# A change to a kernel

A Trainium2 kernel in Tile for eight cores. Each change is traced through the code before it is run; then its result is given, and at the end why.

## The inputs

From the reference program:

~~~python
D_MODEL = 1024
BATCH = 1
SEQ = 1024
DEPTH = 1
CHUNK = 64
Q_BLOCK = 128
N_HEADS = 8
HEAD_DIM = 128
D_ATT = N_HEADS * HEAD_DIM
D_RNN = D_MODEL
N_RNN_BLOCKS = 8
RNN_BLOCK = D_RNN // N_RNN_BLOCKS
CONV_WIDTH = 4
RG_C = 8.0
D_FF = -(-8 * D_MODEL // (3 * 256)) * 256
D_PLE = 256
DN_ALPHA = float((2 * DEPTH) ** 0.25)
DN_BETA = float((8 * DEPTH) ** -0.25)
LN_EPS = 1e-5
COLS = [D_ATT, D_ATT, D_ATT, N_HEADS, D_RNN, D_RNN, D_MODEL, D_MODEL]
N_IN = sum(COLS)
SPLITS = list(np.cumsum(COLS)[:-1].tolist())
kernel_name = "hybrid_fox_rglru_deepnorm_encoder"
_first_inputs = setup_float32
~~~

The reference program's inputs, by name, type and shape, before any split over the cores:

~~~text
x: bfloat16 [1, 1024, 1024]
p: bfloat16 [1, 1, 1024, 256]
ln_in_g: bfloat16 [1024]
ln_in_b: bfloat16 [1024]
w_in: bfloat16 [1, 1024, 7176]
b_forget: bfloat16 [1, 8]
conv_w: bfloat16 [1, 4, 1024]
conv_b: bfloat16 [1, 1024]
rg_w_a: bfloat16 [1, 8, 128, 128]
rg_b_a: bfloat16 [1, 1024]
rg_w_x: bfloat16 [1, 8, 128, 128]
rg_b_x: bfloat16 [1, 1024]
rg_lambda: bfloat16 [1, 1024]
w_branch_att: bfloat16 [1, 1024, 1024]
w_branch_rnn: bfloat16 [1, 1024, 1024]
b_merge: bfloat16 [1, 2, 1024]
w_out: bfloat16 [1, 1024, 1024]
ln_mix_g: bfloat16 [1, 1024]
ln_mix_b: bfloat16 [1, 1024]
w_ffn_in: bfloat16 [1, 1024, 5632]
w_ffn_out: bfloat16 [1, 2816, 1024]
ln_ffn_g: bfloat16 [1, 1024]
ln_ffn_b: bfloat16 [1, 1024]
w_ple: bfloat16 [1, 256, 1024]
w_ple_gate: bfloat16 [1, 1024, 1024]
b_ple_gate: bfloat16 [1, 1024]
ln_ple_g: bfloat16 [1, 1024]
ln_ple_b: bfloat16 [1, 1024]
~~~

## The kernel

This version passes the check below. Parts that the changes do not touch are left out, as marked.

~~~python
import math
from concourse import mybir
import concourse.bass as bass
from concourse.libnrt import PhysicalAddress, get_dma_mask_from_physical, logical_to_physical_core_id
from concourse.masks import make_identity
BF = mybir.dt.bfloat16
F32 = mybir.dt.float32
ACT = mybir.ActivationFunctionType
ALU = mybir.AluOpType
AX = mybir.AxisListType
ALPHA = float(2 ** 0.25)
EPS = 1e-5
SCALE = 1.0 / math.sqrt(128.0)
NEG = -1.0e30
ORD = {mybir.EngineType.PE, mybir.EngineType.Activation, mybir.EngineType.DVE, mybir.EngineType.SP}
MESH = ("core_a", "core_b", "hbm")
def input_shard_spec():
    return {
        "x": (None, MESH, None),
        "p": (None, None, MESH, None),
        "b_forget": (None, MESH),
        "conv_w": (None, None, MESH),
# ... lines 23 to 31 left out
def _target(arm, r):
    base = arm.logical - arm.logical % 8
    phys = logical_to_physical_core_id(base + r, arm.pa.node_id)
    return (PhysicalAddress.from_phys(phys, node_id=arm.pa.node_id),
            get_dma_mask_from_physical(arm.pa.phys, phys))
def _mask_to(arm, src, dst):
    base = arm.logical - arm.logical % 8
    a, b = (logical_to_physical_core_id(base + r, arm.pa.node_id) for r in (src, dst))
    return get_dma_mask_from_physical(a, b)
def kernel(tc, ins, outs):
    nc = tc.nc
    out = outs[0]
    ins = {k: v[tuple(slice(None) for _ in v.shape)] for k, v in ins.items()}
    x = ins["x"]
    G = [list(range(8))]
    POOL = mybir.EngineType.Pool
    with tc.sbuf_pool(name="sb", bufs=1) as sb, tc.psum_pool(name="ps", bufs=1) as ps, tc.sbuf_pool(name="ov", bufs=1) as ov:
        def T(shape, dt, name, **kw):
            return sb.tile(shape, dt, name=name, **kw)
        def bank(dt=F32):
            return ps.tile([128, 512 if dt == F32 else 1024], dt, name="bk", tag="bk", bufs=8)
        def two():
            return [bank(), bank()]
        sm = bank
        H2 = (slice(0, 512), slice(512, 1024))
        def w2():
            return T([128, 1024], BF, "w2", tag="w2", bufs=14)
        def w16():
            return T([128, 8, 1024], BF, "w16", tag="w16", bufs=3)
        def half_bf():
            return T([128, 512], BF, "hb16", tag="hb16", bufs=14)
        def half_f():
            return T([128, 512], F32, "hf32", tag="hf32", bufs=5)
        def f32buf(i):
            return ov.tile([128, 1024], F32, name="fb%d" % i, offset=4096 * i)
        pid = nc.sync.partition_id()
        hid_ = pid % 2
        SYNC = mybir.DependencyInfo(mybir.DependencyClass.Sync, mybir.DependencyReason.DATA)
        def after(inst, earlier):
            tc.add_manual_dep(inst.ins, earlier.ins.name, SYNC, reason="pace loads")
        loads = []
        gate = []
        def ld(o, src, depth=3, **kw):
            i = nc.sync.dma_start(out=o, in_=src, **kw)
            if len(loads) >= depth:
                after(i, loads[-depth])
            for g in gate:
                after(i, g)
            gate.clear()
            loads.append(i)
        xr = w2()
# ... lines 83 to 96 left out
        def load_slice(nm, off):
            w = w2()[:].rearrange("p (k c) -> p k c", c=128)
            ld(w, w_in[:, :, bass.ds(pid * 128 + off, 128)])
            wst[nm] = w
# ... lines 101 to 106 left out
        def load_w16(src, k0, k1):
            w = w16()
            v = src.rearrange("(k p) n -> p k n", p=128)
            for k in range(k0, k1):
                ld(w[:, k - k0, :], v[:, k, :])
            return w
        fsrc = ins["w_ffn_in"][0].rearrange("(k p) n -> p k n", p=128)
        w_fi = []
        def load_fi(k):
            if k < 5:
                w = T([128, 2, 1408], BF, "w_fi%d" % k)
            else:
                w = ov.tile([128, 2, 1408], BF, name="w_fi%d" % k, offset=5632 * (k - 5))
            for g in range(2):
                ld(w[:, g, :], fsrc[:, k, bass.ds(hid_ * 1408 + 2816 * g, 1408)])
            w_fi.append(w)
        ident = T([128, 128], BF, "ident")
        make_identity(nc, ident[:])
        trif = T([128, 128], F32, "trif")
        nc.gpsimd.memset(trif[:], 1.0)
        nc.gpsimd.affine_select(out=trif[:], in_=trif[:], compare_op=ALU.is_ge, fill=0.0, base=0,
                                pattern=[[1, 128]], channel_multiplier=-1)
        mskq = T([128, 128], BF, "mskq")
        nc.gpsimd.memset(mskq[:], 0.0)
        nc.gpsimd.affine_select(out=mskq[:], in_=mskq[:], compare_op=ALU.is_ge, fill=NEG, base=0,
                                pattern=[[-1, 128]], channel_multiplier=1)
        mskk = T([128, 128], BF, "mskk")
        nc.gpsimd.memset(mskk[:], 0.0)
        nc.gpsimd.affine_select(out=mskk[:], in_=mskk[:], compare_op=ALU.is_ge, fill=NEG, base=0,
                                pattern=[[1, 128]], channel_multiplier=-1)
        tiny = T([128, 1], F32, "tiny")
        nc.vector.memset(tiny[:], 1.0e-37)
        lnh = T([128, 1], F32, "lnh")
        nc.vector.memset(lnh[:], math.log(0.5))
        mhalf = T([128, 1], F32, "mhalf")
        nc.gpsimd.memset(mhalf[:], -0.5)
        cmean = T([128, 2], BF, "cmean")
        nc.vector.memset(cmean[:, 0:1], 1.0 / 1024)
        nc.vector.memset(cmean[:, 1:2], -1.0 / 1024)
        epst = T([1, 1], F32, "epst")
        nc.vector.memset(epst[:], EPS / (ALPHA * ALPHA))
        ones = T([128, 128], BF, "ones")
        nc.vector.memset(ones[:], 1.0)
        onesf = T([128, 128], F32, "onesf")
        nc.vector.memset(onesf[:], 1.0)
        identf = T([64, 64], F32, "identf")
        nc.vector.tensor_copy(out=identf[:], in_=ident[0:64, 0:64])
        sel = T([16, 8], BF, "sel")
        nc.vector.tensor_tensor(out=sel[:], in0=ident[0:16, 0:8], in1=ident[0:16, 8:16], op=ALU.add)
        U = T([128, 8192], BF, "U")
        d_all = [U[:, 4096 * h:4096 * h + 4096].rearrange("p (r f) -> p r f", r=8) for h in range(2)]
        hA = U[:, 0:4096].rearrange("p (r f) -> p r f", r=8)
        hB = U[:, 4096:8192].rearrange("p (r f) -> p r f", r=8)
        rcv = [T([128, 8, 128], BF, "rcv%d" % i) for i in range(4)]
        vc = T([128, 16], F32, "vc")
        vcb = T([128, 10], F32, "vcb")
        vcc = T([128, 32], F32, "vcc")
        def columns(dst, v, n):
            vt = sm(BF)
            nc.tensor.transpose(vt[:, 0:n], v[:], ident[0:n, 0:n])
            return nc.vector.tensor_copy(out=dst[:], in_=vt[:, 0:n])
        columns(vc, vecA, 16)
        def row_stats(y, eps, name, p=slice(0, 128)):
            st = T([128, 2, 6], F32, name + "st")
            for c in range(2):
                nc.vector.bn_stats(out=st[p, c, :], in_=y[c])
            mv = T([128, 2], F32, name + "mv")
            nc.vector.bn_aggr(out=mv[p, :], in_=st[p, :, :].rearrange("p a b -> p (a b)"))
            ve = T([128, 1], F32, name + "ve")
            nc.vector.tensor_scalar(out=ve[p, :], in0=mv[p, 1:2], scalar1=eps, scalar2=None, op0=ALU.add)
            rs = T([128, 1], F32, name + "rs")
            nc.gpsimd.tensor_tensor(out=rs[p, :], in0=ve[p, :], in1=mhalf[p, :], op=ALU.pow)
            return mv, rs
        warm_src = T([128, 512], BF, "warm_src")
        nc.vector.memset(warm_src[:], 0.0)
        def warm(n):
            t = bank()
            for _ in range(n):
                nc.tensor.matmul(t[:], ident[:], warm_src[:], start=True, stop=True)
        def ln_transposed(n, vc, vg, vb, dst, sp=5):
            ta, tb = sm(BF), sm(BF)
            for k in range(8):
                t = ta if k < sp else tb
                o = (k if k < sp else k - sp) * 128
                nc.tensor.transpose(t[:, o:o + 128], n[:, k * 128:(k + 1) * 128], ident[:])
            for k in range(8):
                t = ta if k < sp else tb
                o = (k if k < sp else k - sp) * 128
                if k >= sp:
                    nc.scalar.activation(out=dst[:, k, :], in_=t[:, o:o + 128], func=ACT.Identity,
                                         bias=vc[:, vb + k:vb + k + 1], scale=vc[:, vg + k:vg + k + 1])
                else:
                    last = nc.vector.tensor_scalar(out=dst[:, k, :], in0=t[:, o:o + 128],
                                                   scalar1=vc[:, vg + k:vg + k + 1],
                                                   scalar2=vc[:, vb + k:vb + k + 1], op0=ALU.mult, op1=ALU.add)
            return last
        with tc.collective(replica_groups=G,
                           shared_outs=[U[:]] + [r[:] for r in rcv], sems=8) as cc, tc.manual_schedule(engines=ORD):
            mv0, rs0 = row_stats([xr[:, 0:512], xr[:, 512:1024]], EPS, "l0")
            n0 = w2()
            for c in range(2):
                nc.vector.tensor_scalar(out=n0[:, H2[c]], in0=xr[:, H2[c]], scalar1=mv0[:, 0:1], scalar2=rs0[:],
                                        op0=ALU.subtract, op1=ALU.mult)
            warm(2)
            h0T = T([128, 8, 128], BF, "h0T")
            lastev = ln_transposed(n0, vc, 0, 8, h0T, sp=4)
            after(columns(vcb, vecB, 10), lastev)
            warm(8)
            for i, h in enumerate((hA, hB)):
                cc.remote_dma_broadcast_einops(h, h0T[:, 4 * i:4 * i + 4, :].rearrange("p k s -> p (k s)"),
                                               remote_sem=cc.sems[i], repeat="R p f -> S p R f")
            gate.append(lastev)
            gate.append(cc.last_trigger)
            ld(wvf[:, :, 0:128], w_in[:, :, bass.ds(pid * 128 + 2048, 128)])
            ld(wvf[:, :, 128:129], w_in[:, :, bass.ds(pid + 3072, 1)], allow_slow_non_contiguous=True)
            load_slice("k", 1024)
            rgw = T([128, 2, 128], BF, "rgw")
            ld(rgw[:, 0, :], ins["rg_w_a"][0, 0])
            ld(rgw[:, 1, :], ins["rg_w_x"][0, 0])
            for nm, off in (("ry", 4104), ("ga", 5128), ("gb", 6152)):
                load_slice(nm, off)
# ... lines 228 to 234 left out
            for k in range(5):
                load_fi(k)
            cc.wait_inc(cc.sems[0], 16, acquire=[hA])
            cc.wait_inc(cc.sems[1], 16, acquire=[hB])
            def hs(k, blk):
                return (hA if k < 4 else hB)[:, blk, (k % 4) * 128:(k % 4 + 1) * 128]
            def hmov(k, half):
                return (hA if k < 4 else hB)[:, 4 * half:4 * half + 4, (k % 4) * 128:(k % 4 + 1) * 128]
# ... lines 243 to 255 left out
            def proj_mm(t, nm, half, k):
                nc.tensor.matmul(t[:], wst[nm][:, k, :], hmov(k, half), start=(k == 0), stop=(k == 7))
            def proj(nm):
                t = two()
                for half in range(2):
                    for k in range(8):
                        proj_mm(t[half], nm, half, k)
                return t
            fq = []
            def queue(nm):
                t = [None, None]
                for half in range(2):
                    for k in range(8):
                        fq.append((nm, t, half, k))
                return t
            def fill(n):
                for _ in range(min(n, len(fq))):
                    nm, t, half, k = fq.pop(0)
                    if k == 0:
                        t[half] = bank()
                    proj_mm(t[half], nm, half, k)
# ... lines 277 to 295 left out
            V = T([128, 8, 129], BF, "V")
# ... lines 297 to 374 left out
            def score_max(i):
                L = (i + 1) * 128
                for c in range(0, L, 512):
                    e = min(L, c + 512)
                    n = e - c
                    t = bank()
                    nc.tensor.matmul(t[:, 0:n], qT[:, i * 128:(i + 1) * 128], kT[:, c:e], start=True, stop=e < L)
                    if e == L:
                        nc.tensor.matmul(t[:, n - 128:n], ident[:], mskq[:], start=False, stop=True)
                    nc.vector.tensor_tensor_reduce(out=t[:, 0:n], in0=t[:, 0:n], in1=ncb[:, c:e], scale=1.0,
                                                   scalar=mpos[:, i:i + 1] if c else -3.0e38, op0=ALU.add, op1=ALU.max,
                                                   accum_out=mpos[:, i:i + 1])
            def max_split(half):
                ii = slice(4 * half, 4 * half + 4)
                nc.vector.tensor_scalar(out=mhl[:, ii, 0], in0=mpos[:, ii], scalar1=-1.0, scalar2=None, op0=ALU.mult)
                nc.vector.scalar_tensor_tensor(out=mhl[:, ii, 1], in0=mpos[:, ii], scalar=-1.0, in1=mhl[:, ii, 0],
                                               op0=ALU.mult, op1=ALU.subtract)
            def max_rows(half):
                tp = sm(BF)
                for i in range(4):
                    nc.tensor.transpose(tp[0:2, i * 128:(i + 1) * 128], mhl[:, 4 * half + i, :], ident[:])
                nc.vector.tensor_copy(out=mT[:, half * 512:(half + 1) * 512], in_=tp[0:2, 0:512])
            probs = {}
            def score_exp(half, j):
                q0 = max(j * 128, half * 512)
                n = (half + 1) * 512 - q0
                s = sm()
                pT = half_bf()
                nc.tensor.matmul(s[:, 0:n], kT[:, j * 128:(j + 1) * 128], qT[:, q0:q0 + n], start=True, stop=False)
                if j >= 4 * half:
                    nc.tensor.matmul(s[:, 0:128], ident[:], mskk[:], start=False, stop=False)
                nc.tensor.matmul(s[:, 0:n], ones[0:2, :], mT[:, q0:q0 + n], start=False, stop=True)
                nc.scalar.activation(out=pT[:, 0:n], in_=s[:, 0:n], func=ACT.Exp, bias=negc[:, j:j + 1], scale=SCALE)
                probs[half, j] = (pT, q0)
            def weigh(half):
                acc = two()
                for b in range(4):
                    qb = 4 * half + b
                    o = (b % 2) * 129
                    for j in range(qb + 1):
                        pT, q0 = probs[half, j]
                        nc.tensor.matmul(acc[b // 2][:, o:o + 129], pT[:, qb * 128 - q0:qb * 128 - q0 + 128], V[:, j, :],
                                         start=(j == 0), stop=(j == qb))
                return acc
            def normalise(acc):
                accv = [t[:, 0:258].rearrange("p (b c) -> p b c", c=129) for t in acc]
                rec = T([128, 2, 2], F32, "rec", bufs=2)
                an = half_bf()
                for h in range(2):
                    nc.vector.reciprocal(out=rec[:, h, :], in_=accv[h][:, :, 128])
                    nc.vector.tensor_tensor(out=an[:, h * 256:(h + 1) * 256].rearrange("p (b c) -> p b c", c=128),
                                            in0=accv[h][:, :, 0:128],
                                            in1=rec[:, h, :].rearrange("p (b o) -> p b o", o=1).broadcast_to([128, 2, 128]),
                                            op=ALU.mult)
                return an
            def flip(an, half):
                at = sm(BF)
                for b in range(4):
                    nc.tensor.transpose(at[:, b * 128:(b + 1) * 128], an[:, b * 128:(b + 1) * 128], ident[:])
                nc.vector.tensor_copy(out=att[:, half * 512:(half + 1) * 512], in_=at[:, 0:512])
            def a2a(i, src):
                cc.remote_dma_broadcast_einops(rcv[i][:], src[:].rearrange("p (b s) -> p b s", s=128),
                                               remote_sem=cc.sems[3 if i == 3 else 2], rearrange="R p S f -> S p R f")
            ry = queue("ry")
            ga = queue("ga")
            gb = queue("gb")
            for i in range(4):
                score_max(i)
            max_split(0)
            fill(4)
            score_max(4)
            score_max(5)
# ... lines 447 to 454 left out
            max_split(1)
            nc.vector.scalar_tensor_tensor(out=th[:], in0=a2[:], scalar=1.0, in1=th[:], op0=ALU.add, op1=ALU.mult)
            acc0 = weigh(0)
            fill(2)
# ... lines 459 to 476 left out
            hst = th
            nc.vector.tensor_tensor_scan(out=hst[:], data0=av[:], data1=ti[:], initial=0.0, op0=ALU.mult, op1=ALU.add)
            gl = w2()
            fill(14)
            for h in range(2):
                nc.scalar.activation(out=gl[:, H2[h]], in_=ry[h][:], func=ACT.Gelu_apprx_tanh)
            nc.vector.tensor_tensor(out=gl[:], in0=hst[:], in1=gl[:], op=ALU.mult)
            a2a(2, gl)
            fill(48)
            for i, t in enumerate((ga, gb)):
                g = w2()
                for h in range(2):
                    nc.scalar.activation(out=g[:, H2[h]], in_=t[h][:], func=ACT.Tanh, bias=hb[:, 2 + i:3 + i],
                                         scale=0.5)
                nc.vector.tensor_scalar(out=g[:], in0=g[:], scalar1=1.0, scalar2=0.5 / ALPHA, op0=ALU.add,
                                        op1=ALU.mult)
                a2a(i, g)
            for k in range(5, 8):
                load_fi(k)
            cc.wait_inc(cc.sems[3], 16, acquire=[rcv[3][:]])
            cc.wait_inc(cc.sems[2], 48, acquire=[r[:] for r in rcv[0:3]])
            w_ple = []
            for k in range(2):
                w = w2()
                ld(w[:], ins["w_ple"][0, k * 128:(k + 1) * 128, :])
                w_ple.append(w)
            prT = sm(BF)
            for k in range(2):
                nc.tensor.transpose(prT[:, k * 128:(k + 1) * 128], pr[:, k * 128:(k + 1) * 128], ident[:])
            pTs = T([128, 2, 128], BF, "pTs")
            nc.vector.tensor_scalar(out=pTs[:].rearrange("p k s -> p (k s)"), in0=prT[:, 0:256], scalar1=0.5 / ALPHA,
                                    scalar2=None, op0=ALU.mult)
            mT_ = w2()[:].rearrange("p (m s) -> p m s", s=128)
            columns(vcc, vecC, 32)
            wide = []
            for i in range(4):
                w = T([128, 8, 64], BF, "wide%d" % i)
                nc.vector.tensor_copy(out=w[:], in_=vcc[:, 8 * i:8 * i + 8].rearrange(
                    "p (k o) -> p k o", o=1).broadcast_to([128, 8, 64]))
                wide.append(w[:].rearrange("p k s -> p (k s)"))
            RS = (slice(0, 64), slice(64, 128))
            EPS2 = EPS / (ALPHA * ALPHA)
            def run(g, ns=None):
                left = ns
                for cost in g:
                    if left is not None:
                        left -= cost
                        if left <= 0:
                            return
            def run_all(g):
                for _ in g:
                    pass
            def chain(*gs):
                for g in gs:
                    yield from g
            m1 = [half_bf() for _ in range(2)]
            def branch(h, w, i, post):
                for c in range(2):
                    t = bank()
                    for m in range(4):
                        mm = 4 * c + m
                        for k in range(8):
                            nc.tensor.matmul(t[:, m * 64:(m + 1) * 64], w[:, k, mm * 128:(mm + 1) * 128],
                                             rcv[i][:, k, RS[h]], start=(k == 0), stop=(k == 7))
                            yield 33
                    post(h, c, t)
            def gated(i, c, h):
                return rcv[i][:, 4 * c:4 * c + 4, RS[h]]
            merged = [half_bf() for _ in range(2)]
            def q256(t, c):
                return t[:, c * 256:(c + 1) * 256]
            def as3(ap):
                return ap.rearrange("p (m s) -> p m s", s=64)
            def post_a(h, c, t):
                nc.vector.tensor_tensor(out=as3(q256(m1[h], c)), in0=as3(t[:, 0:256]), in1=gated(0, c, h), op=ALU.mult)
            def post_b(h, c, t):
                m2 = half_bf()
                nc.vector.tensor_tensor(out=as3(m2[:, 0:256]), in0=as3(t[:, 0:256]), in1=gated(1, c, h), op=ALU.mult)
                nc.vector.tensor_tensor(out=q256(merged[h], c), in0=q256(m1[h], c), in1=m2[:, 0:256], op=ALU.add)
            def project(h, banks):
                for c in range(2):
                    t = bank()
                    banks.append(t)
                    for m in range(4):
                        mm = 4 * c + m
                        for k in range(8):
                            nc.tensor.matmul(t[:, m * 64:(m + 1) * 64], w_o[:, k, mm * 128:(mm + 1) * 128],
                                             merged[h][:, k * 64:(k + 1) * 64], start=(k == 0), stop=(k == 7))
                            yield 33
            def norm_columns(banks, res, g, b, dst, filler, name, fills=(1100, 900, 700)):
                y, sq = half_bf(), half_bf()
                for c in range(2):
                    nc.vector.tensor_tensor(out=as3(q256(y, c)), in0=as3(banks[c][:, 0:256]),
                                            in1=res[:, 4 * c:4 * c + 4, :], op=ALU.add)
                    nc.scalar.activation(out=q256(sq, c), in_=q256(y, c), func=ACT.Square)
                run(filler, fills[0])
                st = bank()
                for k in range(8):
                    nc.tensor.matmul(st[0:64, 0:2], y[:, k * 64:(k + 1) * 64], cmean[:], start=(k == 0), stop=(k == 7))
                nc.tensor.matmul(st[0:64, 2:3], onesf[0:1, 0:64], epst[:], start=True, stop=False)
                for k in range(8):
                    nc.tensor.matmul(st[0:64, 2:3], sq[:, k * 64:(k + 1) * 64], cmean[:, 0:1], start=False,
                                     stop=(k == 7))
                sc = T([64, 4], F32, name + "sc")
                dgs = T([64, 2, 64], F32, name + "dgs")
                nc.vector.tensor_copy(out=sc[:, 0:2], in_=st[0:64, 0:2])
                nc.vector.scalar_tensor_tensor(out=sc[:, 2:3], in0=sc[:, 0:1], scalar=sc[:, 1:2], in1=st[0:64, 2:3],
                                               op0=ALU.mult, op1=ALU.add)
                nc.gpsimd.tensor_tensor(out=sc[:, 3:4], in0=sc[:, 2:3], in1=mhalf[0:64, :], op=ALU.pow)
                nc.vector.tensor_scalar(out=dgs[:, 0, :], in0=identf[:], scalar1=sc[:, 1:2], scalar2=None, op0=ALU.mult)
                run(filler, fills[1])
                nc.tensor.matmul(st[:, 64:128], onesf[0:64, :], dgs[:, 0, :], start=True, stop=True)
                def spread(t, n):
                    return t.rearrange("p (o s) -> p o s", o=1).broadcast_to([128, n, 64])
                yc, t = half_bf(), half_bf()
                for c in range(2):
                    nc.vector.tensor_tensor(out=as3(q256(yc, c)), in0=as3(q256(y, c)), in1=spread(st[:, 64:128], 4),
                                            op=ALU.add)
                    if c == 0:
                        nc.vector.tensor_scalar(out=dgs[:, 1, :], in0=identf[:], scalar1=sc[:, 3:4], scalar2=None,
                                                op0=ALU.mult)
                nc.vector.tensor_tensor(out=yc[:], in0=yc[:], in1=g, op=ALU.mult)
                run(filler, fills[2])
                br = bank()
                nc.tensor.matmul(br[:, 0:64], onesf[0:64, :], dgs[:, 1, :], start=True, stop=True)
                nc.vector.tensor_tensor(out=as3(t[:]), in0=as3(yc[:]), in1=spread(br[:, 0:64], 8), op=ALU.mult)
                nc.vector.tensor_tensor(out=dst, in0=as3(t[:]), in1=as3(b), op=ALU.add)
            def swap(src, dst, sem):
                for arm in tc.SwitchCoreId([POOL]):
                    to, m = _target(arm, (arm.logical % 8) ^ 1)
                    cc.remote_dma_fused([bass.RemoteDMATransfer(dma_engine_mask=m, srcs=[src], dsts=[
                        bass.Dst(dst, rid=to.rid, pnc=to.pnc, write_sem=sem.sem)])])
                cc.wait_inc(sem, 16, acquire=[dst])
            h1T = [T([128, 8, 64], BF, "h1T%d" % h) for h in range(2)]
            h1pv = [U[:, 4096 * h:4096 * h + 512].rearrange("p (k s) -> p k s", k=8) for h in range(2)]
            fpp = [rcv[3][:].rearrange("p k s -> p (k s)")[:, H2[h]] for h in range(2)]
            pleT = T([128, 8, 128], BF, "pleT")
            def embed():
                for c in range(2):
                    t = bank()
                    for m in range(4):
                        for k in range(2):
                            nc.tensor.matmul(t[:, m * 128:(m + 1) * 128],
                                             w_ple[k][:, (4 * c + m) * 128:(4 * c + m + 1) * 128], pTs[:, k, :],
                                             start=(k == 0), stop=(k == 1))
                            yield 60
                    nc.scalar.copy(out=pleT[:, 4 * c:4 * c + 4, :], in_=t[:].rearrange("p (m s) -> p m s", s=128))
            run(branch(0, w_ba, 3, post_a))
# ... lines 625 to 627 left out
            run(project(0, y1[0]))
            fl1 = chain(branch(1, w_br, 2, post_b), embed(), project(1, y1[1]))
            norm_columns(y1[0], h0T[:, :, RS[0]], wide[0], wide[1], h1T[0][:], fl1, "a0")
            swap(h1T[0][:], h1pv[0], cc.sems[4])
            run(fl1)
            w_fo = load_w16(ins["w_ffn_out"][0], 0, 8)
            w_fo2 = []
            for f in range(8, 11):
                w = w2()
                ld(w[:], ins["w_ffn_out"][0, f * 128:(f + 1) * 128, :])
                w_fo2.append(w)
            w_pg = load_w16(ins["w_ple_gate"][0], 0, 8)
            bpg = w2()
            ld(bpg[0:1, :], ins["b_ple_gate"])
            pgr, pbr = half_bf(), half_bf()
            for t, nm in ((pgr, "ln_ple_g"), (pbr, "ln_ple_b")):
                for c in range(2):
                    ld(t[RS[c], :], ins[nm][:, H2[c]].broadcast_to([64, 512]))
            def fo(f):
                return w_fo[:, f, :] if f < 8 else w_fo2[f - 8]
            def hidden(hT, out):
                for f0, nf in ((0, 8), (8, 3)):
                    g, u = bank(), bank()
                    for w, t in ((0, g), (1, u)):
                        for f in range(nf):
                            for k in range(8):
                                nc.tensor.matmul(t[:, f * 64:(f + 1) * 64],
                                                 w_fi[k][:, w, (f0 + f) * 128:(f0 + f + 1) * 128], hT[:, k, :],
                                                 start=(k == 0), stop=(k == 7))
                                yield 33
                    n = nf * 64
                    tt, sg, hd = half_bf(), half_f(), half_bf()
                    nc.scalar.activation(out=tt[:, 0:n], in_=g[:, 0:n], func=ACT.Tanh, scale=0.5)
                    nc.vector.scalar_tensor_tensor(out=sg[:, 0:n], in0=tt[:, 0:n], scalar=1.0, in1=g[:, 0:n],
                                                   op0=ALU.add, op1=ALU.mult)
                    nc.vector.scalar_tensor_tensor(out=hd[:, 0:n], in0=sg[:, 0:n], scalar=0.5 / ALPHA, in1=u[:, 0:n],
                                                   op0=ALU.mult, op1=ALU.mult)
                    out.append(hd)
            def contract(hid, banks):
                for c in range(2):
                    t = bank()
                    banks.append(t)
                    for m in range(4):
                        mm = 4 * c + m
                        for f in range(11):
                            nc.tensor.matmul(t[:, m * 64:(m + 1) * 64], fo(f)[:, mm * 128:(mm + 1) * 128],
                                             hid[f // 8][:, f % 8 * 64:f % 8 * 64 + 64], start=(f == 0),
                                             stop=(f == 10))
                            yield 33
            def partial_out(hid, h):
                yp = []
                run(contract(hid, yp))
                fps = half_bf()
                nc.vector.tensor_copy(out=q256(fps, 0), in_=yp[0][:, 0:256])
                nc.scalar.copy(out=q256(fps, 1), in_=yp[1][:, 0:256])
                swap(fps[:], fpp[h], cc.sems[6 + h])
            def own_out(hid, h):
                y2 = []
                run(contract(hid, y2))
                rx2 = half_f()
                nc.vector.tensor_tensor(out=as3(rx2[:]), in0=h1T[h][:], in1=as3(fpp[h]), op=ALU.add)
                return y2, as3(rx2[:])
            own = [[], []]
            peer = [[], []]
            fl2 = hidden(h1T[0], own[0])
            norm_columns(y1[1], h0T[:, :, RS[1]], wide[0], wide[1], h1T[1][:], fl2, "a1")
            swap(h1T[1][:], h1pv[1], cc.sems[5])
            run(fl2)
            run(hidden(h1pv[0], peer[0]))
# ... lines 697 to 699 left out
            fl3 = hidden(h1T[1], own[1])
            norm_columns(y2a, ra, wide[2], wide[3], h2T[:, :, RS[0]], fl3, "b0")
            run(fl3)
            run(hidden(h1pv[1], peer[1]))
            partial_out(peer[1], 1)
            y2b, rb = own_out(own[1], 1)
            oh = [half_bf(), half_bf()]
            def gate(h, zg):
                for c in range(2):
                    t = bank()
                    zg.append(t)
                    for m in range(4):
                        d = slice((4 * c + m) * 128, (4 * c + m + 1) * 128)
                        nc.tensor.matmul(t[:, m * 64:(m + 1) * 64], bpg[0:1, d], ones[0:1, 0:64], start=True,
                                         stop=False)
                        yield 33
                        for k in range(8):
                            nc.tensor.matmul(t[:, m * 64:(m + 1) * 64], w_pg[:, k, d], h2T[:, k, RS[h]], start=False,
                                             stop=(k == 7))
                            yield 33
            def finish(h, zg):
                tz, e, u = half_bf(), half_bf(), half_f()
                y = T([128, 4, 3, 64], BF, "y3", bufs=2)
                sq = T([128, 4, 3, 64], BF, "sq3", bufs=2)
                for c in range(2):
                    k4 = slice(4 * c, 4 * c + 4)
                    nc.scalar.activation(out=q256(tz, c), in_=zg[c][:, 0:256], func=ACT.Tanh, scale=0.5)
                    nc.vector.scalar_tensor_tensor(out=as3(q256(e, c)), in0=as3(q256(tz, c)), scalar=1.0,
                                                   in1=pleT[:, k4, RS[h]], op0=ALU.add, op1=ALU.mult)
                    nc.vector.tensor_tensor(out=y[:, :, c, :], in0=as3(q256(e, c)), in1=h2T[:, k4, RS[h]],
                                            op=ALU.add)
                    if c == 0:
                        nc.gpsimd.tensor_copy(out=y[:, :, 2, :], in_=y[:, :, 0, :])
                for c in range(3):
                    nc.scalar.activation(out=sq[:, :, c, :], in_=y[:, :, c % 2, :], func=ACT.Square)
                yield
                def pair(t, k):
                    return t[:, k // 2, k % 2:k % 2 + 2, :].rearrange("p c s -> p (c s)")
                st, rows = bank(), bank()
                for k in range(8):
                    nc.tensor.matmul(st[:, 0:2], pair(y, k), cmean[:], start=(k == 0), stop=(k == 7))
                nc.tensor.matmul(st[:, 2:3], onesf[0:1, :], epst[:], start=True, stop=False)
                for k in range(8):
                    nc.tensor.matmul(st[:, 2:3], pair(sq, k), cmean[:, 0:1], start=False, stop=(k == 7))
                for m in range(4):
                    nc.tensor.matmul(rows[:, m * 128:(m + 1) * 128], pair(y, 2 * m), ident[:], start=True, stop=True)
                sc = T([128, 4], F32, "c%dsc" % h)
                nc.vector.tensor_copy(out=sc[:, 0:2], in_=st[:, 0:2])
                nc.vector.scalar_tensor_tensor(out=sc[:, 2:3], in0=sc[:, 0:1], scalar=sc[:, 1:2], in1=st[:, 2:3],
                                               op0=ALU.mult, op1=ALU.add)
                nc.gpsimd.tensor_tensor(out=sc[:, 3:4], in0=sc[:, 2:3], in1=mhalf[:], op=ALU.pow)
                nc.vector.scalar_tensor_tensor(out=u[:], in0=rows[:], scalar=sc[:, 0:1], in1=pgr[:],
                                               op0=ALU.subtract, op1=ALU.mult)
                nc.vector.scalar_tensor_tensor(out=oh[h][:], in0=u[:], scalar=sc[:, 3:4], in1=pbr[:],
                                               op0=ALU.mult, op1=ALU.add)
                for arm in tc.SwitchCoreId([POOL]):
                    me = arm.logical % 8
                    if me != 0:
                        to, m = _target(arm, 0)
                        cc.remote_dma_fused([bass.RemoteDMATransfer(dma_engine_mask=m, srcs=[oh[h][:]], dsts=[
                            bass.Dst(d_all[h][:, me, :], rid=to.rid, pnc=to.pnc, write_sem=cc.sems[h].sem)])])
                    else:
                        inc = sum(bin(_mask_to(arm, r, 0)).count("1") for r in range(1, 8))
                        cc.wait_inc(cc.sems[h], inc, acquire=[d_all[h][:, 1:8, :]])
            first = pid == 0
            outv = out[0].rearrange("(r h s) (c f) -> h c s r f", h=2, s=64, c=2)
            def store(h):
                for c in range(2):
                    nc.sync.dma_start(out=outv[h, c, :, 0, :], in_=oh[h][RS[c], :], cond=first)
                for c in range(2):
                    nc.sync.dma_start(out=outv[h, c, :, 1:8, :], in_=d_all[h][RS[c], 1:8, :], cond=first)
            zga, zgb = [], []
            fl4 = gate(0, zga)
            norm_columns(y2b, rb, wide[2], wide[3], h2T[:, :, RS[1]], fl4, "b1")
            run(fl4)
            fa, fb = finish(0, zga), finish(1, zgb)
            next(fa)
            run(gate(1, zgb))
            run_all(fa)
            next(fb)
            run_all(fb)
            store(0)
            store(1)
~~~

## The check

Each version is built for the chip and then run in the instruction-level simulator with its race detector on. The run must end, and the outputs must be finite and agree with the reference within bounds. A version can fail by a data race, a semaphore race, a deadlock, NaN or inf, wrong values, a read of memory that it has not written, or a refusal by the build. The simulator fills memory that was never written with NaN and refuses most reads of bytes that still belong to an earlier tile. Tile gives a tile its slot at its first write; tiles of one tag take their slots in the order in which the code first writes them, while other ready work may be reordered; a deadlock over slots is found when the kernel is built.

## Change 1, to the kernel above

~~~diff
--- before.py
+++ after.py
@@ -55,7 +55,7 @@
         sm = bank
         H2 = (slice(0, 512), slice(512, 1024))
         def w2():
-            return T([128, 1024], BF, "w2", tag="w2", bufs=14)
+            return T([128, 1024], BF, "w2", tag="w2", bufs=13)
         def w16():
             return T([128, 8, 1024], BF, "w16", tag="w16", bufs=3)
         def half_bf():
@@ -138,13 +138,18 @@
         nc.vector.memset(tiny[:], 1.0e-37)
         lnh = T([128, 1], F32, "lnh")
         nc.vector.memset(lnh[:], math.log(0.5))
-        mhalf = T([128, 1], F32, "mhalf")
-        nc.gpsimd.memset(mhalf[:], -0.5)
         cmean = T([128, 2], BF, "cmean")
         nc.vector.memset(cmean[:, 0:1], 1.0 / 1024)
         nc.vector.memset(cmean[:, 1:2], -1.0 / 1024)
-        epst = T([1, 1], F32, "epst")
-        nc.vector.memset(epst[:], EPS / (ALPHA * ALPHA))
+        mhalf = T([128, 1], F32, "mhalf")
+        nc.gpsimd.memset(mhalf[:], -0.5)
+        eps2 = EPS / (ALPHA * ALPHA)
+        fr, ex = math.frexp(eps2)
+        hi = math.ldexp(round(fr * 256) / 256, ex)
+        epsc = T([128, 1], BF, "epsc")
+        nc.vector.memset(epsc[:], 0.0)
+        nc.vector.memset(epsc[0:1, :], hi)
+        nc.vector.memset(epsc[32:33, :], eps2 - hi)
         ones = T([128, 128], BF, "ones")
         nc.vector.memset(ones[:], 1.0)
         onesf = T([128, 128], F32, "onesf")
@@ -166,16 +171,21 @@
             nc.tensor.transpose(vt[:, 0:n], v[:], ident[0:n, 0:n])
             return nc.vector.tensor_copy(out=dst[:], in_=vt[:, 0:n])
         columns(vc, vecA, 16)
+        def rsqrt(o, var, eps=None):
+            n = var.shape[0]
+            if eps:
+                ve = T([n, 1], F32, "ve")
+                nc.vector.tensor_scalar(out=ve[:], in0=var, scalar1=eps, scalar2=None, op0=ALU.add)
+                var = ve[:]
+            nc.gpsimd.tensor_tensor(out=o, in0=var, in1=mhalf[0:n, :], op=ALU.pow)
         def row_stats(y, eps, name, p=slice(0, 128)):
             st = T([128, 2, 6], F32, name + "st")
             for c in range(2):
                 nc.vector.bn_stats(out=st[p, c, :], in_=y[c])
             mv = T([128, 2], F32, name + "mv")
             nc.vector.bn_aggr(out=mv[p, :], in_=st[p, :, :].rearrange("p a b -> p (a b)"))
-            ve = T([128, 1], F32, name + "ve")
-            nc.vector.tensor_scalar(out=ve[p, :], in0=mv[p, 1:2], scalar1=eps, scalar2=None, op0=ALU.add)
             rs = T([128, 1], F32, name + "rs")
-            nc.gpsimd.tensor_tensor(out=rs[p, :], in0=ve[p, :], in1=mhalf[p, :], op=ALU.pow)
+            rsqrt(rs[p, :], mv[p, 1:2], eps)
             return mv, rs
         warm_src = T([128, 512], BF, "warm_src")
         nc.vector.memset(warm_src[:], 0.0)
@@ -434,7 +444,7 @@
                 nc.vector.tensor_copy(out=att[:, half * 512:(half + 1) * 512], in_=at[:, 0:512])
             def a2a(i, src):
                 cc.remote_dma_broadcast_einops(rcv[i][:], src[:].rearrange("p (b s) -> p b s", s=128),
-                                               remote_sem=cc.sems[3 if i == 3 else 2], rearrange="R p S f -> S p R f")
+                                               remote_sem=cc.sems[3 if i >= 2 else 2], rearrange="R p S f -> S p R f")
             ry = queue("ry")
             ga = queue("ga")
             gb = queue("gb")
@@ -491,10 +501,11 @@
                 nc.vector.tensor_scalar(out=g[:], in0=g[:], scalar1=1.0, scalar2=0.5 / ALPHA, op0=ALU.add,
                                         op1=ALU.mult)
                 a2a(i, g)
+            gate.append(cc.last_trigger)
             for k in range(5, 8):
                 load_fi(k)
-            cc.wait_inc(cc.sems[3], 16, acquire=[rcv[3][:]])
-            cc.wait_inc(cc.sems[2], 48, acquire=[r[:] for r in rcv[0:3]])
+            cc.wait_inc(cc.sems[3], 32, acquire=[r[:] for r in rcv[2:4]])
+            cc.wait_inc(cc.sems[2], 32, acquire=[r[:] for r in rcv[0:2]])
             w_ple = []
             for k in range(2):
                 w = w2()
@@ -506,7 +517,6 @@
             pTs = T([128, 2, 128], BF, "pTs")
             nc.vector.tensor_scalar(out=pTs[:].rearrange("p k s -> p (k s)"), in0=prT[:, 0:256], scalar1=0.5 / ALPHA,
                                     scalar2=None, op0=ALU.mult)
-            mT_ = w2()[:].rearrange("p (m s) -> p m s", s=128)
             columns(vcc, vecC, 32)
             wide = []
             for i in range(4):
@@ -515,7 +525,6 @@
                     "p (k o) -> p k o", o=1).broadcast_to([128, 8, 64]))
                 wide.append(w[:].rearrange("p k s -> p (k s)"))
             RS = (slice(0, 64), slice(64, 128))
-            EPS2 = EPS / (ALPHA * ALPHA)
             def run(g, ns=None):
                 left = ns
                 for cost in g:
@@ -573,7 +582,7 @@
                 st = bank()
                 for k in range(8):
                     nc.tensor.matmul(st[0:64, 0:2], y[:, k * 64:(k + 1) * 64], cmean[:], start=(k == 0), stop=(k == 7))
-                nc.tensor.matmul(st[0:64, 2:3], onesf[0:1, 0:64], epst[:], start=True, stop=False)
+                nc.tensor.matmul(st[0:64, 2:3], ones[:, 0:64], epsc[:], start=True, stop=False)
                 for k in range(8):
                     nc.tensor.matmul(st[0:64, 2:3], sq[:, k * 64:(k + 1) * 64], cmean[:, 0:1], start=False,
                                      stop=(k == 7))
@@ -582,7 +591,7 @@
                 nc.vector.tensor_copy(out=sc[:, 0:2], in_=st[0:64, 0:2])
                 nc.vector.scalar_tensor_tensor(out=sc[:, 2:3], in0=sc[:, 0:1], scalar=sc[:, 1:2], in1=st[0:64, 2:3],
                                                op0=ALU.mult, op1=ALU.add)
-                nc.gpsimd.tensor_tensor(out=sc[:, 3:4], in0=sc[:, 2:3], in1=mhalf[0:64, :], op=ALU.pow)
+                rsqrt(sc[:, 3:4], sc[:, 2:3])
                 nc.vector.tensor_scalar(out=dgs[:, 0, :], in0=identf[:], scalar1=sc[:, 1:2], scalar2=None, op0=ALU.mult)
                 run(filler, fills[1])
                 nc.tensor.matmul(st[:, 64:128], onesf[0:64, :], dgs[:, 0, :], start=True, stop=True)
@@ -637,8 +646,11 @@
                 ld(w[:], ins["w_ffn_out"][0, f * 128:(f + 1) * 128, :])
                 w_fo2.append(w)
             w_pg = load_w16(ins["w_ple_gate"][0], 0, 8)
-            bpg = w2()
-            ld(bpg[0:1, :], ins["b_ple_gate"])
+            bpg = T([8, 128], BF, "bpg")
+            ld(bpg[:], ins["b_ple_gate"].rearrange("o (k p) -> (o k) p", p=128))
+            blk = T([8, 8, 64], BF, "blk")
+            nc.vector.tensor_copy(out=blk[:], in_=ident[0:8, 0:8].rearrange("p (k o) -> p k o", o=1).broadcast_to(
+                [8, 8, 64]))
             pgr, pbr = half_bf(), half_bf()
             for t, nm in ((pgr, "ln_ple_g"), (pbr, "ln_ple_b")):
                 for c in range(2):
@@ -667,12 +679,16 @@
                 for c in range(2):
                     t = bank()
                     banks.append(t)
-                    for m in range(4):
+                    if c == 0:
+                        nc.tensor.matmul(t[:, 0:256], ident[:], warm_src[:, 0:256], start=True, stop=False)
+                        yield 110
+                    for m, fs in [(m, fs) for fs in ((range(8), range(8, 11)) if c == 0 else (range(11),))
+                                  for m in range(4)]:
                         mm = 4 * c + m
-                        for f in range(11):
+                        for f in fs:
                             nc.tensor.matmul(t[:, m * 64:(m + 1) * 64], fo(f)[:, mm * 128:(mm + 1) * 128],
-                                             hid[f // 8][:, f % 8 * 64:f % 8 * 64 + 64], start=(f == 0),
-                                             stop=(f == 10))
+                                             hid[f // 8][:, f % 8 * 64:f % 8 * 64 + 64],
+                                             start=(f == 0 and c == 1), stop=(f == 10 and (c == 1 or m == 3)))
                             yield 33
             def partial_out(hid, h):
                 yp = []
@@ -708,14 +724,13 @@
                 for c in range(2):
                     t = bank()
                     zg.append(t)
+                    nc.tensor.matmul(t[:, 0:256], bpg[:], blk[:, 4 * c:4 * c + 4, :], start=True, stop=False)
+                    yield 120
                     for m in range(4):
                         d = slice((4 * c + m) * 128, (4 * c + m + 1) * 128)
-                        nc.tensor.matmul(t[:, m * 64:(m + 1) * 64], bpg[0:1, d], ones[0:1, 0:64], start=True,
-                                         stop=False)
-                        yield 33
                         for k in range(8):
                             nc.tensor.matmul(t[:, m * 64:(m + 1) * 64], w_pg[:, k, d], h2T[:, k, RS[h]], start=False,
-                                             stop=(k == 7))
+                                             stop=(k == 7 and m == 3))
                             yield 33
             def finish(h, zg):
                 tz, e, u = half_bf(), half_bf(), half_f()
@@ -738,7 +753,7 @@
                 st, rows = bank(), bank()
                 for k in range(8):
                     nc.tensor.matmul(st[:, 0:2], pair(y, k), cmean[:], start=(k == 0), stop=(k == 7))
-                nc.tensor.matmul(st[:, 2:3], onesf[0:1, :], epst[:], start=True, stop=False)
+                nc.tensor.matmul(st[:, 2:3], ones[:], epsc[:], start=True, stop=False)
                 for k in range(8):
                     nc.tensor.matmul(st[:, 2:3], pair(sq, k), cmean[:, 0:1], start=False, stop=(k == 7))
                 for m in range(4):
@@ -747,29 +762,40 @@
                 nc.vector.tensor_copy(out=sc[:, 0:2], in_=st[:, 0:2])
                 nc.vector.scalar_tensor_tensor(out=sc[:, 2:3], in0=sc[:, 0:1], scalar=sc[:, 1:2], in1=st[:, 2:3],
                                                op0=ALU.mult, op1=ALU.add)
-                nc.gpsimd.tensor_tensor(out=sc[:, 3:4], in0=sc[:, 2:3], in1=mhalf[:], op=ALU.pow)
+                rsqrt(sc[:, 3:4], sc[:, 2:3])
                 nc.vector.scalar_tensor_tensor(out=u[:], in0=rows[:], scalar=sc[:, 0:1], in1=pgr[:],
                                                op0=ALU.subtract, op1=ALU.mult)
-                nc.vector.scalar_tensor_tensor(out=oh[h][:], in0=u[:], scalar=sc[:, 3:4], in1=pbr[:],
-                                               op0=ALU.mult, op1=ALU.add)
+                for c, sem in pieces(h):
+                    nc.vector.scalar_tensor_tensor(out=oh[h][:, c], in0=u[:, c], scalar=sc[:, 3:4], in1=pbr[:, c],
+                                                   op0=ALU.mult, op1=ALU.add)
+                    collect(h, c, sem)
+            def pieces(h):
+                return ((H2[0], cc.sems[0]),) if h == 0 else ((slice(0, 256), cc.sems[1]), (slice(256, 512), cc.sems[3]))
+            def collect(h, c, sem):
                 for arm in tc.SwitchCoreId([POOL]):
                     me = arm.logical % 8
                     if me != 0:
                         to, m = _target(arm, 0)
-                        cc.remote_dma_fused([bass.RemoteDMATransfer(dma_engine_mask=m, srcs=[oh[h][:]], dsts=[
-                            bass.Dst(d_all[h][:, me, :], rid=to.rid, pnc=to.pnc, write_sem=cc.sems[h].sem)])])
+                        cc.remote_dma_fused([bass.RemoteDMATransfer(dma_engine_mask=m, srcs=[oh[h][:, c]], dsts=[
+                            bass.Dst(d_all[h][:, me, c], rid=to.rid, pnc=to.pnc, write_sem=sem.sem)])])
                     else:
                         inc = sum(bin(_mask_to(arm, r, 0)).count("1") for r in range(1, 8))
-                        cc.wait_inc(cc.sems[h], inc, acquire=[d_all[h][:, 1:8, :]])
+                        cc.wait_inc(sem, inc, acquire=[d_all[h][:, 1:8, c]])
             first = pid == 0
             outv = out[0].rearrange("(r h s) (c f) -> h c s r f", h=2, s=64, c=2)
             def store(h):
                 for c in range(2):
                     nc.sync.dma_start(out=outv[h, c, :, 0, :], in_=oh[h][RS[c], :], cond=first)
-                for c in range(2):
-                    nc.sync.dma_start(out=outv[h, c, :, 1:8, :], in_=d_all[h][RS[c], 1:8, :], cond=first)
+                for f, _ in pieces(h):
+                    for c in range(2):
+                        nc.sync.dma_start(out=outv[h, c, :, 1:8, f], in_=d_all[h][RS[c], 1:8, f], cond=first)
             zga, zgb = [], []
-            fl4 = gate(0, zga)
+            def idle(n):
+                t = bank()
+                for _ in range(n):
+                    nc.tensor.matmul(t[:], ident[:], warm_src[:], start=True, stop=True)
+                    yield 216
+            fl4 = chain(gate(0, zga), idle(4))
             norm_columns(y2b, rb, wide[2], wide[3], h2T[:, :, RS[1]], fl4, "b1")
             run(fl4)
             fa, fb = finish(0, zga), finish(1, zgb)
~~~

### Trace

1. The diff in order.
- `w2` goes from 14 to 13 slots.
- `epst` is replaced by `epsc` [128,1] bf16; `mhalf` moves.
- `rsqrt` is new, with tile `ve`; `row_stats` uses it.
- `a2a`: index 2 moves from `cc.sems[2]` to `cc.sems[3]`.
- A `gate` entry is added before `load_fi(5..7)`. The waits become 32 on `sems[3]` and 32 on `sems[2]`.
- `mT_` and `EPS2` are removed.
- The epsilon matmuls in `norm_columns` and `finish` use `ones` and `epsc`.
- `bpg` becomes [8,128]; `blk` [8,8,64] is new.
- `contract` gets a zero matmul and a split loop for c=0.
- `gate(h, zg)` adds the bias with one matmul per bank.
- `finish` is cut into `pieces`: h=0 on `sems[0]`, h=1 on `sems[1]` and `sems[3]`. `store` follows the pieces.
- `idle` is appended to `fl4`.

2. `w2` slots. `mT_` is never written in the printed lines, so it took no slot. `bpg` was written late, when the printed live tiles are two `w_ple` and three `w_fo2`. The mid-kernel peak lies in left-out lines (243 to 255, 297 to 374), so whether 13 slots are enough there cannot be counted.

3. `epsc`. Is every row written before it is read? `memset(epsc[:], 0.0)` covers all 128 rows, then rows 0 and 32 get `hi` and `eps2 - hi`. `math.frexp` gives `fr` in [0.5, 1), so `round(fr * 256) / 256` has eight significant bits and is exact in bf16; the remainder rounds harmlessly. The matmul sums 128 rows of ones against `epsc` and yields `hi + lo`. `start=True` on column 2 clears the bank's bits, but columns 0:2 have already finished their chain, and the Trainium skill's PSUM page says bits are cleared, not data. The value is right.

4. `rsqrt`. In `row_stats` `eps` is 1e-5, which is truthy, so `ve` is written by `tensor_scalar` and then read by `pow`. In `norm_columns` `var` is `sc[:, 2:3]` with 64 rows, so `mhalf[0:64, :]` matches. In `finish` n=128. All operands are in SBUF, which GpSimd may read. `mhalf` is still memset before use. Nothing is lost.

5. The first use of `sems[3]`. Each core's `a2a(3)` and `a2a(2)` increment it on every core. `a2a` gave 16 for one broadcast in the old code (16 and 48 for one and three), so two give 32, and `sems[2]` with indices 0 and 1 gives 32. The `acquire` lists are `rcv[2:4]` and `rcv[0:2]`, matching the regrouping. Up to here the counts agree.

6. The second use of `sems[3]`. `pieces(1)` returns `(slice(256, 512), cc.sems[3])`, and `collect` has cores 1..7 send to core 0 with `write_sem=sem.sem`. Core 0 then does `cc.wait_inc(sem, inc, ...)`. Can core 2's late increment land on core 0's `sems[3]` while core 0 is still in `cc.wait_inc(cc.sems[3], 32, ...)`?

7. Test it by following what core 2 needs before its `collect(1, slice(256, 512), sems[3])`. It needs the four exchanges from all eight cores in its own `rcv`, then `swap`s with `(arm.logical % 8) ^ 1`, which is core 3, on `sems[4..7]`. Core 3 in turn needs only its own exchanges and core 2. After its two `h0T` broadcasts, core 0 takes part only by having issued its four `a2a` calls. Those are issued before `cc.wait_inc(cc.sems[3], 32, ...)`, so they say nothing about that wait having passed. No printed line carries a message from core 0 to cores 2..7 after the wait.

8. A schedule: core 5's exchange data reaches core 2 and core 3 but is delayed on its way to core 0. Core 0's `sems[3]` is short of 32. Cores 2 and 3 complete everything and send the last piece, whose completions increment core 0's `sems[3]`. The wait for 32 can then be met by the wrong increments, with part of `rcv[2]` or `rcv[3]` not landed. The DMA page of the Trainium skill describes the same fault for transfers sharing one semaphore: another transfer's early completions fill the count.

9. Do the older reuses of `sems[0]` and `sems[1]` have the same hole? Their first waits are `cc.wait_inc(cc.sems[0], 16, acquire=[hA])` and the one for `hB`. Core 0's projections read `hA` and `hB`, and its `a2a` payloads depend on those projections. Core 2's final send depends on core 0's `a2a` payload. So core 0's early waits precede any late increment on `sems[0]` or `sems[1]`. That chain protects 0 and 1, and `sems[3]` has no such chain. Core 1 alone is ordered with core 0, through `swap`.

10. `gate.append(cc.last_trigger)`: the first load of `load_fi(5)` waits for the `a2a(1, g)` trigger. That trigger needs `gb`, whose weights were loaded earlier, and not `w_fi` 5 to 7. No cycle shows. `gate` is still the list here; the function of that name is bound after the last `ld`.

11. `contract`, c=0. The zero matmul over columns 0:256 has `start=True` and sets the bits with 0; then m=0..3 with f 0..7, then m=0..3 with f 8..10, all `start=False`, and `stop` at f=10, m=3. Every term is added once. For c=1, m=0 begins with `start=True` at f=0 and ends at f=10 before m=1 begins, so one open group at a time. `hid[1]` exists because `hidden` has been run through.

12. `gate(h, zg)`. `blk[j, k, s]` is 1 where j=k, from `ident[0:8, 0:8]`. The product of `bpg[:]` and `blk[:, 4c:4c+4, :]` puts `bpg[4c+m, p]` into column block m, which is the bias at feature (4c+m)*128+p. `blk` is written by DVE and `bpg` by its load before the reads. The 8-row operands start at partition 0 and are legal.

13. `idle` takes one bank beside `y2b` (2), `zga` (2), `st` and `br`: seven of eight. `warm_src` is still allocated with its own slot.

14. Output pieces: h=0 gives 0:512; h=1 gives 0:256 and 256:512, covering `d_all[h][:, 1:8, :]` wholly. `store` reads each piece with the same slices, and the block r=0 comes from `oh`. The indices close.

15. Weighing: the arithmetic changes hold; the `w2` reduction is open only for left-out lines. The reuse of `sems[3]` leaves an increment from cores 2..7 unordered with core 0's wait for 32, a matter of missing order rather than of timing luck, so a semaphore race detector should report it. The forecast is a failure by a semaphore race.

Verdict before the run: it fails with a semaphore race (chance of passing: 9 in 100).

### Result

The version failed with a semaphore race.

~~~text
concourse.bass_interp.WorkerRaceCondition: Worker process crashed during simulation: 1 (exit code 1)
Worker 1 raised bass_rust.SemaphoreRace: core 5 (I-5916) increments semaphore 104:collective_3_88 from 48 to 56 and is ordered neither after PE's earlier waits for it nor after every update those waits counted: on hardware it may be what one of them saw instead.
~~~

## Trying a fix

Steps 6 to 8 found it: semaphore 104, `collective_3_88`, is `cc.sems[3]`. PE's wait counted 32, so core 5's 48-to-56 increment belongs to `pieces(1)`'s second piece. By step 9 only `sems[0]` and `sems[1]` are protected, so both pieces need `sems[1]` under one summed wait.

~~~diff
--- before.py
+++ after.py
@@ -771,5 +771,5 @@
                     collect(h, c, sem)
             def pieces(h):
-                return ((H2[0], cc.sems[0]),) if h == 0 else ((slice(0, 256), cc.sems[1]), (slice(256, 512), cc.sems[3]))
+                return ((H2[0], cc.sems[0]),) if h == 0 else ((slice(0, 256), cc.sems[1]), (slice(256, 512), cc.sems[1]))
             def collect(h, c, sem):
                 for arm in tc.SwitchCoreId([POOL]):
@@ -779,7 +779,7 @@
                         cc.remote_dma_fused([bass.RemoteDMATransfer(dma_engine_mask=m, srcs=[oh[h][:, c]], dsts=[
                             bass.Dst(d_all[h][:, me, c], rid=to.rid, pnc=to.pnc, write_sem=sem.sem)])])
-                    else:
-                        inc = sum(bin(_mask_to(arm, r, 0)).count("1") for r in range(1, 8))
-                        cc.wait_inc(sem, inc, acquire=[d_all[h][:, 1:8, c]])
+                    elif c.stop == 512:
+                        inc = len(pieces(h)) * sum(bin(_mask_to(arm, r, 0)).count("1") for r in range(1, 8))
+                        cc.wait_inc(sem, inc, acquire=[d_all[h][:, 1:8, :]])
             first = pid == 0
             outv = out[0].rearrange("(r h s) (c f) -> h c s r f", h=2, s=64, c=2)
~~~

Late increments now reach only `sems[0]` and `sems[1]`, whose early waits come before core 0's exchange payloads. Each piece of `h=1` adds one `inc`; the single wait announces two, so no intermediate threshold can be filled by the other piece. `h=0` still announces one. A new risk is core 0's empty arm for the first piece. A pass is likely. Chance of passing: 83 in 100.

The patched version passed the check.

The pass confirms that both `h=1` pieces on `sems[1]` under one summed wait are ordered; the patched version was not run on a chip. The patch cures the fault and keeps two sends. It gives up the separate wait, so the store of columns 0:256 also waits for 256:512. "both pieces need `sems[1]`" is too strong: a push on a slot without an earlier wait would need no such order. No other printed place needs mending.

## Why change 1 failed

The rule comes from the message: an increment must be ordered after the earlier waits on that semaphore, or after every update those waits counted. Before the change the last pushes used only `cc.sems[0]` and `cc.sems[1]`, and core 0's `a2a` payloads depend on its reads of `hA` and `hB`. The change puts the second piece of `h=1` on `cc.sems[3]`, and nothing orders core 5's push there after PE's wait for 32 or after all the exchange increments which that wait counted.

On a chip a wrong read would need an exchange push to core 0 to lag past the whole feed-forward phase, which neither code nor message shows, and in the reported order 32 was already passed.

The trace in hindsight. The forecast before the first run was right and the cause is the one reported. Step 7 decided it: cores 2 to 7 get nothing from core 0 after its wait.

Step 6 is false in "core 0 is still in `cc.wait_inc(cc.sems[3], 32, ...)`": that call only declares the count, and PE waits at its reads of `rcv`. Step 8's delayed exchange was not what ran; the count was already above 32.

Step 9's chain for `cc.sems[0]` and `cc.sems[1]` is supported by the patched version, which reuses both. Step 2 rested on left-out lines; the patched version keeps 13 `w2` slots, so that doubt is settled. The changes of steps 3, 11, 12 and 13 remain in it too.

To carry over. When a later remote push reuses a semaphore slot, check for each sender that some message from the receiver, sent after its earlier waits on that slot, reaches that sender, directly or through other cores, before the push, or that the push is ordered after every increment those waits counted; exchanges between pairs of cores do not supply it for the other pairs.
